# A change to a kernel

A Trainium2 kernel in raw Bass. Each change is traced through the code before it is run; then its result is given, and at the end why.

## The inputs

From the reference program:

~~~python
D_MODEL = 1024
BATCH = 1
SEQ = 256
DEPTH = 2
N_MIXERS = 2
N_A_LAYERS = (DEPTH + 1) // 2
N_B_LAYERS = DEPTH // 2
S5_WIDTH = D_MODEL // 2
S5_GROUP = 16
S5_GROUPS = S5_WIDTH // S5_GROUP
S5_STATE = 64
DT_MIN = 0.001
DT_MAX = 0.1
SB_HEAD_DIM = 64
SB_HEADS = D_MODEL // SB_HEAD_DIM
Q_BLOCK = 128
D_FF = 7 * D_MODEL // 2
N_EXPERTS = 8
TOP_K = 2
NORM_EPS = 1e-6
kernel_name = "hybrid_s5_stickbreaking_moe_sandwich_adaln"
_drawn_inputs = setup_inputs
def setup_inputs(seed: int = 0) -> dict:
    key = jax.random.key(seed)
    ks = jax.random.split(key, 24)
    f32 = jnp.float32
    def nrm(k, shape, std):
        return std * jax.random.normal(k, shape, f32)
    d, w, g, p, hh = D_MODEL, S5_WIDTH, S5_GROUPS, S5_STATE, S5_GROUP
    return {
        "x": nrm(ks[0], (BATCH, SEQ, d), 1.0),
        "c": nrm(ks[1], (BATCH, d), 1.0),
        "ada_w": nrm(ks[2], (DEPTH, d, 6 * d), d ** -0.5),
        "ada_b": nrm(ks[3], (DEPTH, 6 * d), 0.02),
        "norm_g": 1.0 + nrm(ks[4], (DEPTH, 4, d), 0.02),
        "s5_w_in": nrm(ks[5], (N_A_LAYERS, d, w), d ** -0.5),
        "s5_lambda_re": -0.5 + nrm(ks[6], (N_A_LAYERS, g, p), 0.01),
        "s5_lambda_im": math.pi * jnp.arange(p, dtype=f32) + nrm(ks[7], (N_A_LAYERS, g, p), 0.01),
        "s5_b_re": nrm(ks[8], (N_A_LAYERS, g, p, hh), (2.0 * hh) ** -0.5),
        "s5_b_im": nrm(ks[9], (N_A_LAYERS, g, p, hh), (2.0 * hh) ** -0.5),
        "s5_c_re": nrm(ks[10], (N_A_LAYERS, g, hh, p), 0.5 ** 0.5),
        "s5_c_im": nrm(ks[11], (N_A_LAYERS, g, hh, p), 0.5 ** 0.5),
        "s5_d": nrm(ks[12], (N_A_LAYERS, g, hh), 1.0),
        "s5_log_step": jax.random.uniform(ks[13], (N_A_LAYERS, g), f32,
                                          math.log(DT_MIN), math.log(DT_MAX)),
        "s5_w_out": nrm(ks[14], (N_A_LAYERS, w, 2 * d), w ** -0.5),
        "sb_w_qkv": nrm(ks[15], (N_B_LAYERS, d, 3 * d), d ** -0.5),
        "sb_w_out": nrm(ks[16], (N_B_LAYERS, d, d), d ** -0.5),
        "ffn_w_gate_up": nrm(ks[17], (N_A_LAYERS, d, 2 * D_FF), d ** -0.5),
        "ffn_w_down": nrm(ks[18], (N_A_LAYERS, D_FF, d), D_FF ** -0.5),
        "moe_w_router": nrm(ks[19], (N_B_LAYERS, d, N_EXPERTS), d ** -0.5),
        "moe_b_router": nrm(ks[20], (N_B_LAYERS, N_EXPERTS), 0.01),
        "moe_w_gate_up": nrm(ks[21], (N_B_LAYERS, N_EXPERTS, d, 2 * D_FF), d ** -0.5),
        "moe_w_down": nrm(ks[22], (N_B_LAYERS, N_EXPERTS, D_FF, d), D_FF ** -0.5),
    }
def setup_inputs(seed=0):
    import zlib
    import numpy as np
    out = dict(_drawn_inputs(seed))
    spreads = {}
    factors = {}
    for name, (base, spread) in spreads.items():
        noise = np.random.default_rng([zlib.crc32(name.encode()), seed]).standard_normal(out[name].shape)
        drawn = base * np.exp(spread * noise) if base else spread * noise
        out[name] = __import__('jax').numpy.asarray(drawn.astype(out[name].dtype))
    for name, factor in factors.items():
        out[name] = (out[name] * factor).astype(out[name].dtype)
    return out
~~~

## The kernel

This version passes the check below. Parts that the changes do not touch are left out, as marked.

~~~python
import math
from contextlib import ExitStack
import concourse.bass as bass
from concourse import mybir
F32 = mybir.dt.float32
F32R = mybir.dt.float32r
I32 = mybir.dt.int32
U32 = mybir.dt.uint32
ALU = mybir.AluOpType
ACT = mybir.ActivationFunctionType
AX = mybir.AxisListType
P = 128
D = 1024
KD = D // P
# ... lines 15 to 17 left out
NBLK = W5 // P
HG = 16
NS = 64
TPB = 4
NT = NBLK * TPB
# ... lines 23 to 26 left out
NE = 8
# ... lines 28 to 37 left out
G_BANK, U_BANK, T_BANK, S_BANK, Y_BANK = 0, 1, 2, 3, 4
# ... lines 39 to 73 left out
    return N_MOE + {2: 3, 3: 4, 4: 2}.get(g, g)
def pair_turn(p, what, f):
    return p * (PER_PAIR // RING) + pair_place(what, f) // RING
# ... lines 77 to 89 stand in the diff
            return ctx.enter_context(nc.sbuf_tensor(name, shape, dt))
        def sem(name):
            return ctx.enter_context(nc.semaphore(name))
        ps = ctx.enter_context(nc.psum_tensor("ps", [P, 8, 512], F32))
        x_sb = sb("x_sb", [P, TT, D])
        hn = sb("hn", [P, TT, D])
        ident = sb("ident", [P, P])
        ones = sb("ones", [P, P])
        tri = sb("tri", [P, 2 * P])
        incl, strict = tri[:, 0:P], tri[:, P:2 * P]
# ... lines 100 to 113 stand in the diff
        with ExitStack() as first:
            ring, hT, gg, junk, tbuf, arena = (first.enter_context(nc.sbuf_tensor(name, shape, F32)) for name, shape in (
                ("ring", [P, RING, GRAN]), ("hT", [P, KD, SEQ]), ("gg", [P, D]), ("junk", [P, D]), ("tbuf", [P, D]),
                ("arena", [P, ARENA])))
        with ExitStack() as second:
            def sb2(name, shape):
                return second.enter_context(nc.sbuf_tensor(name, shape, F32))
# ... lines 121 to 125 left out
        with ExitStack() as third:
            def sb3(name, shape):
                return third.enter_context(nc.sbuf_tensor(name, shape, F32))
# ... lines 129 to 137 left out
        def view(at, shape):
            n = math.prod(shape)
            names = [f"d{i}" for i in range(len(shape))]
            ap = arena[:, at:at + n]
            if len(shape) == 1:
                return ap
            return ap.rearrange(f"p ({' '.join(names)}) -> p {' '.join(names)}",
                                **{k: v for k, v in zip(names, shape)})
        class Place:
            def __init__(self):
                self.at = 0
            def __call__(self, *shape):
                v = view(self.at, shape)
# ... lines 151 to 154 left out
        resp = pl(2, NT, CHUNK + 1, 32)
        toep = pl(TPB, NBLK, P)
        at_u = pl.at
        uT = pl(NT, NC)
        cosT, sinT, magT = pl(NT, NC), pl(NT, NC), pl(NT, NC)
# ... lines 160 to 167 stand in the diff
        yT = hT[:, 0:NBLK, :]
        u_raw = hn[:, 0, :].rearrange("p (b j c) -> p b j c", b=NBLK, j=CHUNK)
        yg = cosT
        lags = tbuf[:, 0:896].rearrange("p (b k h) -> p b k h", b=NBLK, k=2 * CHUNK - 1)
        skips = tbuf[:, 896:1024].rearrange("p (b h) -> p b h", b=NBLK)
        same = rows[:, 512:544]
# ... lines 174 to 177 left out
        silu_ff = junk[:, :].rearrange("p (c n) -> p c n", c=2)
# ... lines 179 to 205 left out
        sg2 = c32[:, :, :].rearrange("p a b -> p (a b)")
# ... lines 207 to 211 left out
        scT2 = gw_flat[:, 0:SEQ]
        g2 = gw_flat[:, SEQ:SEQ + TT * W2].rearrange("p (t n) -> p t n", n=W2)
        gw2 = ysb_flat[:, 0:TT * 3 * P].rearrange("p (t n) -> p t n", n=3 * P)
# ... lines 215 to 224 stand in the diff
        part_out, mod_ps, mod_out, mod_done = sem("part_out"), sem("mod_ps"), sem("mod_out"), sem("mod_done")
        ss_done, rs_done, ry_done, xn_done, hT_ps, hT_act, hT_dve = (
            sem("ss_done"), sem("rs_done"), sem("ry_done"), sem("xn_done"), sem("hT_ps"), sem("hT_act"), sem("hT_dve"))
        x_new, ys_done, yw_done, diag_done, gg_ps = sem("x_new"), sem("ys_done"), sem("yw_done"), sem("diag_done"), sem("gg_ps")
# ... lines 229 to 236 stand in the diff
            sem("v_ps"), sem("rot_done"), sem("resp_dve"), sem("state_done"), sem("resp_done"), sem("toep_ps"),
            sem("toep_done"), sem("y5_ps"))
        gelu_done, wo_ps, sig_done, glu_done = sem("gelu_done"), sem("wo_ps"), sem("sig_done"), sem("glu_done")
        gate1_done, up1_done = sem("gate1_done"), sem("up1_done")
        silu_done, act_done, tr_done, aT_done = sem("silu_done"), sem("act_done"), sem("tr_done"), sem("aT_done")
        whi_done, wlo_done, xhi_done, xlo_done, ahi_done = (
            sem("whi_done"), sem("wlo_done"), sem("xhi_done"), sem("xlo_done"), sem("ahi_done"))
        qk_done, v_out, zsize_done = sem("qk_done"), sem("v_out"), sem("zsize_done")
        q_xhi, q_xlo, q_whi, q_wlo, q_half, plain_done = (
            sem("q_xhi"), sem("q_xlo"), sem("q_whi"), sem("q_wlo"), sem("q_half"), sem("plain_done"))
        z_ps, exp_done, ln_done, sp_done, spm_done = (
            sem("z_ps"), sem("exp_done"), sem("ln_done"), sem("sp_done"), sem("spm_done"))
        sfx_ps, wexp_done, w_done, o_ps, o_done = (
            sem("sfx_ps"), sem("wexp_done"), sem("w_done"), sem("o_ps"), sem("o_done"))
        lg_ps, lmax_done, pexp_done, sel_done, rank_ps, route_done = (
            sem("lg_ps"), sem("lmax_done"), sem("pexp_done"), sem("sel_done"), sem("rank_ps"), sem("route_done"))
        weighted_done, xe_dve = sem("weighted_done"), sem("xe_dve")
        pick_done, onehot_done, xe_ps, xe_act, st_ps, st_done = (
            sem("pick_done"), sem("onehot_done"), sem("xe_ps"), sem("xe_act"), sem("st_ps"), sem("st_done"))
        ysb_act, ysb_dve, sc_ps, sc_done = sem("ysb_act"), sem("ysb_dve"), sem("sc_ps"), sem("sc_done")
        m_silu, m_act, m_tr, m_aT = sem("m_silu"), sem("m_act"), sem("m_tr"), sem("m_aT")
        t_gate, t_up, t_down, t_silu, t_act, t_tr, t_aT = (
            sem("t_gate"), sem("t_up"), sem("t_down"), sem("t_silu"), sem("t_act"), sem("t_tr"), sem("t_aT"))
        h0_read, a3_done = sem("h0_read"), sem("a3_done")
        tables_done, first_x, first_ps = sem("tables_done"), sem("first_x"), sem("first_ps")
        xe1_ps, xe1_done = sem("xe1_ps"), sem("xe1_done")
        pick2_done, onehot2_done, xe2_ps, xe2_scaled, xe2_done = (
# ... lines 264 to 281 stand in the diff
        MODS_OF = ((0, 0), (0, 6), (1, 0), (1, 6))
        def pcol(i):
            return par[:, i, :]
# ... lines 285 to 290 left out
        def g_cols(s, post):
            return cols[:, C_G:C_G + 64].rearrange("p (k r) -> p k r", r=8)[:, :, 2 * s + post]
# ... lines 293 to 304 left out
        def turned(s, k):
            dst, src = hT[:, k, :], ps[:, Y_BANK + k // 2, 256 * (k % 2):256 * (k % 2) + 256]
# ... lines 307 to 387 left out
        def _(sp):
            def load(n, dst, src, turn=None):
                turn = n // RING if turn is None else turn
                above(sp, used[n % RING], turn)
                sp.dma_start(dst, src).then_inc(landed[n % RING], 16)
            def cols512(w, at):
                return w[:, at:at + 512].rearrange("(k p) n -> p k n", p=P)
# ... lines 395 to 401 stand in the diff
                load_ada(0, r)
            wait_landed(sp, ada_place(0, 2))
            load(N_WIN, gran8(N_WIN), cols512(s5_w_in[0], 0))
            for r in range(4, 8):
                load_ada(0, r)
            for h in range(2):
                load(WOUT_PLACES[h], gran4(WOUT_PLACES[h]),
                     s5_w_out[0][:, D * h:D * h + D].rearrange("(k p) n -> p k n", p=P))
            for r in range(8, MODS):
                load_ada(0, r)
            load(ff_place(0), gran8(ff_place(0)), cols512(ffn_w_gate_up[0], 0))
# ... lines 413 to 445 left out
            sp.wait_ge(route_done, 1)
# ... lines 447 to 463 left out
            for tt in range(TT):
                sp.wait_ge(x_new, 7 + tt)
                sp.dma_start(out[0][P * tt:P * tt + P, :], x_sb[:, tt, :]).then_inc(out_written, 16)
            sp.wait_ge(out_written, 16 * TT)
        @block.gpsimd
        def _(pool):
            count = [0]
            def link(ins):
                count[0] += 1
                ins.then_inc(pool_step, 1)
                pool.wait_ge(pool_step, count[0])
            link(pool.memset(ones[:, :], 1.0))
            pool.affine_select(out=ident[:, :], in_=ones[:, :], compare_op=ALU.is_equal, fill=0.0, base=0,
                               pattern=[[-1, P]], channel_multiplier=1).then_inc(consts_done, 1)
            pool.affine_select(out=incl[:, :], in_=ones[:, :], compare_op=ALU.is_ge, fill=0.0, base=0,
                               pattern=[[-1, P]], channel_multiplier=1).then_inc(consts_done, 1)
            pool.affine_select(out=strict[:, :], in_=ones[:, :], compare_op=ALU.is_gt, fill=0.0, base=0,
                               pattern=[[1, P]], channel_multiplier=-1).then_inc(consts_done, 1)
# ... lines 482 to 484 left out
            pool.affine_select(out=pairs[:, :], in_=pairs[:, :], compare_op=ALU.is_ge, fill=0.0, base=63,
                               pattern=[[64, 2]], channel_multiplier=-1).then_inc(consts_done, 1)
            pool.iota(steps[:, :], [[1, SEQ]], base=0, channel_multiplier=0,
                      allow_small_or_imprecise_dtypes=True).then_inc(consts_done, 1)
            link(pool.memset(half[:, :], -0.5))
            pool.wait_ge(consts_done, 5)
# ... lines 491 to 496 left out
            def mod_bias(layer, lo, hi, subs):
                pool.wait_ge(mod_out, (MODS * layer + hi) // 2)
                m = modc[:, layer, lo:hi, :]
                ins = pool.tensor_tensor(m, m, adab[:, :, MODS * layer + lo:MODS * layer + hi].rearrange("p j r -> p r j"),
# ... lines 501 to 503 left out
                    return
                link(ins)
                for s in subs:
# ... lines 507 to 513 stand in the diff
                link(pool.tensor_tensor(lane_sum, lane_sum, ident[:, 64:64 + NE], ALU.add))
                pool.tensor_tensor(lane_sum, lane_sum, ident[:, 96:96 + NE], ALU.add).then_inc(tables_done, 1)
            def expert_tables():
                pool.memset(scT, 0.0).then_inc(st_done, 1)
# ... lines 518 to 520 left out
                for i, w in enumerate((32, 64)):
                    pool.tensor_copy(slots[:, i, 0:P].rearrange("p (g s) -> p g s", s=w),
                                     steps[:, 0:w].unsqueeze(1).to_broadcast([P, P // w, w])).then_inc(tables_done, 1)
                pool.tensor_copy(slots[:, 2, 0:P], steps[:, 0:P]).then_inc(tables_done, 1)
                pool.tensor_copy(slots[:, 2, P:].rearrange("p (g s) -> p g s", s=32),
# ... lines 526 to 533 stand in the diff
            mod_bias(0, 4, 6, ())
            for s in range(4):
                if s:
                    inverse_norm(s, ss_done, rs_done, 0, 8)
# ... lines 538 to 548 left out
                if s == 2:
                    router_lanes()
                if s == 0:
# ... lines 552 to 572 stand in the diff
                    if s == 0:
                        act.wait_ge(x_in, 16)
                    else:
# ... lines 576 to 578 left out
            def hT_evict(s, parts=(0, 1, 4, 5)):
                act.wait_ge(mod_done, s + 1)
                for k in parts:
                    act.wait_ge(hT_ps, 4 * s + k // 2 + 1)
                    dst, src = turned(s, k)
                    act.activation(dst, src, ACT.Identity, bias=shift_col(s, k), scale=scale_c[:, s, k:k + 1]
# ... lines 585 to 597 left out
            def ada_part(i):
                for r in (0, 1):
                    wait_used(act, ada_place(i // 6, 2 * (i % 6) + r))
                act.activation(part(i), ps[:, ada_bank(i), :], ACT.Copy).then_inc(part_out, 1)
# ... lines 602 to 606 left out
            def wv_out(lo, hi):
                for m in range(lo, hi):
                    i, q = divmod(m, TPB)
                    act.wait_ge(bt_ps, m + 1)
                    act.activation(wv[:, i, TPB * q:TPB * q + TPB, :].rearrange("p t n -> p (t n)"), ps[:, 2 + m % 2, :],
                                   ACT.Copy).then_inc(wv_done, 1)
# ... lines 613 to 619 left out
            def u_out(h):
                act.wait_ge(up_ps, h + 1)
                act.wait_ge(bs_done, 2)
# ... lines 623 to 632 left out
            def y_out(h):
                act.wait_ge(yp_ps, h + 1)
                act.activation(yT[:, 2 * h:2 * h + 2, :].rearrange("p b (c j) -> p b j c", j=CHUNK),
                               ps[:, 4 + h, :].rearrange("p (b j c) -> p b j c", b=2, j=CHUNK), ACT.Copy
                               ).then_inc(gelu_done, 1)
            def w_round(g, half):
                if g < PER_EXPERT:
                    wait_landed(act, ff_place(g))
                    if g >= 2:
# ... lines 642 to 661 stand in the diff
            ada_mod(1)
            wv_out(0, 4)
            hT_evict(0)
# ... lines 665 to 667 left out
            act.activation(sinT, sinT, ACT.Sin, scale=SIN_SCALE).then_inc(table_done, 1)
            act.activation(cosT, cosT, ACT.Sin, scale=SIN_SCALE).then_inc(table_done, 1)
            act.wait_ge(blank_done, 2)
            act.wait_ge(ct_done, 8)
            for i in range(2):
                for g in range(2):
                    r = slice(NS * g, NS * g + NS)
                    act.activation(resp[r, i, :, 0, HG * g:HG * g + HG], cT[r, i], ACT.Copy).then_inc(resp_done, 1)
# ... lines 676 to 679 left out
            act.activation(lags[:, :, CHUNK - 1:, :].rearrange("p b k h -> p b (k h)"),
                           ps[:, 3, :].rearrange("p (b n) -> p b n", b=NBLK), ACT.Copy).then_inc(lags_done, 1)
# ... lines 682 to 713 left out
            def a_round(q, ch):
                act.wait_ge(tr_done, q + 1)
                act.activation(aT_hi[:, ch, :, :].rearrange("p k n -> p (k n)").bitcast(F32R),
                               ps[:, T_BANK if ch else U_BANK, :], ACT.Copy).then_inc(ahi_done, 1)
# ... lines 718 to 758 left out
            def q_x(half):
                k = slice(4 * half, 4 * half + 4)
                act.activation(x_hi[:, k, :].bitcast(F32R), hT[:, k, :], ACT.Copy).then_inc(q_xhi, 1)
            def q_round(h):
# ... lines 763 to 769 left out
                act.activation(half_q(h).bitcast(F32R), ff_half(gran(N_QKV + n), half), ACT.Copy).then_inc(q_whi, 1)
# ... lines 771 to 775 left out
            def qk_out(r):
                wait_used(act, N_QKV + r)
                base = 0 if r % 2 else Y_BANK
                act.activation((qT if r < 2 else kT)[:, 4 * (r % 2):4 * (r % 2) + 4, :], ps[:, base:base + 4, 0:256],
                               ACT.Copy, scale=-DH ** -0.5 if r < 2 else 1.0).then_inc(qk_done, 1)
# ... lines 781 to 786 left out
            for h in range(HEADS // 2 + 1):
                b = h % 2
                if h < HEADS // 2:
# ... lines 790 to 794 left out
                    act.activation(z_e[:, b], z_e[:, b], ACT.Exp, scale=-1.0).then_inc(exp_done, 1)
# ... lines 796 to 816 left out
            def gathered_out(e, skipped=False):
                act.wait_ge(xe_ps, 3 * e + 1)
                for k in range(KD // 2):
                    ins = act.activation(xe[:, k, :], ps[:, G_BANK, P * k:P * k + P], ACT.Identity,
                                         bias=shift_col(3, k), scale=scale_c[:, 3, k:k + 1])
# ... lines 822 to 825 left out
                for k in range(KD):
                    ins = act.activation(xt[:, k, :], ps[:, S_BANK, TAIL * k:TAIL * k + TAIL], ACT.Identity,
                                         bias=shift_col(3, k), scale=scale_c[:, 3, k:k + 1])
                ins.then_inc(xe_act, 1)
            for k in range(KD):
                act.wait_ge(xe_ps, k // 3 + 1)
                act.activation(xe[:, k, :], gathered_first(k)[:, 0:P], ACT.Identity, bias=shift_col(3, k),
                               scale=scale_c[:, 3, k:k + 1]).then_inc(first_x, 1)
            for k in range(KD):
                ins = act.activation(xt[:, k, :], gathered_first(k)[:, P:P + TAIL], ACT.Identity, bias=shift_col(3, k),
                                     scale=scale_c[:, 3, k:k + 1])
# ... lines 837 to 856 left out
            def next_out(e, skipped):
                act.wait_ge(xe_ps, 3 * e + 3)
                for k in range(3):
                    ins = act.activation(xe[:, k, :], gathered(k)[:, 0:P], ACT.Identity, bias=shift_col(3, k),
                                         scale=scale_c[:, 3, k:k + 1])
# ... lines 862 to 867 left out
                    ins = act.activation(xt[:, k, :], gathered(k)[:, P:P + TAIL], ACT.Identity, bias=shift_col(3, k),
                                         scale=scale_c[:, 3, k:k + 1])
# ... lines 870 to 877 left out
            def turned_second(p, b, width):
                act.wait_ge(n_tr, p * FB + b + 1)
                dst, src = turned2(T_BANK, aT2, width)
# ... lines 881 to 952 left out
            def pair_light(p):
# ... lines 954 to 960 left out
                for f in range(FB):
# ... lines 962 to 964 left out
                    dst, src = turned2(G_BANK, aT[:, 0], W2)
# ... lines 966 to 984 left out
            with act.Else():
                with nc.Fori(0, NE, engines=[act.engine], hint_back_edge=True) as e:
# ... lines 987 to 993 left out
                    def narrow(passes):
# ... lines 995 to 1013 left out
                        def turned_item(f, ch, width):
# ... lines 1015 to 1019 left out
                            src = ps[:, T_BANK, 0:4 * width].rearrange("p (c r n) -> p r c n", r=shares, n=width)
# ... lines 1021 to 1030 left out
                    def whole(tail):
                        plain = [] if tail else [gate_at(f) for f in range(FB)]
                        def w_round(h):
# ... lines 1034 to 1037 left out
                            if h >= 3:
                                before, part = divmod(h - 3, 2)
# ... lines 1040 to 1066 left out
                        for half in range(2):
                            act.wait_ge(xe_act, 2 * e + 2)
                            act.wait_ge(xe_dve, e + 1)
                            act.activation(x3_hi[:, 4 * half:4 * half + 4, :].bitcast(F32R), xe[:, 4 * half:4 * half + 4, :],
                                           ACT.Copy).then_inc(xhi_done, 1)
# ... lines 1072 to 1094 left out
        def _(dve):
            count = [0]
            def link(ins):
                count[0] += 1
                ins.then_inc(dve_step, 1)
                dve.wait_ge(dve_step, count[0])
# ... lines 1101 to 1124 left out
            def hT_evict(s):
                dve.wait_ge(mod_done, s + 1)
                for k in (2, 3, 6, 7):
                    dve.wait_ge(hT_ps, 4 * s + k // 2 + 1)
                    dst, src = turned(s, k)
# ... lines 1130 to 1145 left out
            def gate_copy(s):
                dve.wait_ge(gg_ps, s + 1)
                src = ps[:, 0:4:3, :] if s == 1 else ps[:, 6:8, :] if s == 0 else ps[:, 2:4, :] if s == 2 else ps[:, 0:2, :]
                dve.tensor_copy(gg[:, :].rearrange("p (a b) -> p a b", a=2), src).then_inc(gg_done, 1)
                dve.wait_ge(gg_done, s + 1)
# ... lines 1151 to 1168 left out
            def angles():
# ... lines 1170 to 1185 left out
                stt(magT, steps[:, 0:NC].unsqueeze(1).to_broadcast([P, NT, NC]), 0.0,
                    pcol(MAG4).unsqueeze(2).to_broadcast([P, NT, NC]), ALU.is_gt, ALU.mult).then_inc(dve_step, 1)
# ... lines 1188 to 1193 left out
            def complex_blocks(dst, done, powers, terms, ops):
                for i in range(2):
                    a, b = terms[i]
                    step(dve.tensor_tensor(wide(junk), by_power(powers[0]), by_channel(a), ALU.mult))
                    link(dve.tensor_tensor(wide(tbuf), by_power(powers[1]), by_channel(b), ALU.mult))
                    for g in range(2):
                        r = slice(NS * g, NS * g + NS)
                        ins = dve.tensor_tensor(dst(i)[r, :, :, HG * g:HG * g + HG], wide(junk)[r], wide(tbuf)[r], ops[i])
                        if g == 0:
                            step(ins)
                        else:
# ... lines 1205 to 1220 stand in the diff
            p1 = 6.28125
            p2 = 0.0019350051879882812
            p3 = TWO_PI - p1 - p2
# ... lines 1224 to 1257 left out
            def times(dst, src, n, by):
                (dr, di), (sr, si) = ((par[:, i:i + n, :] for i in pair) for pair in (dst, src))
                br, bi = (pcol(i).unsqueeze(1).to_broadcast([P, n, NT]) for i in by)
# ... lines 1261 to 1264 left out
                link(dve.tensor_tensor(dr, si, br, ALU.mult))
                link(dve.tensor_tensor(di, di, dr, ALU.add))
                link(dve.tensor_tensor(dr, ta, tb, ALU.subtract))
# ... lines 1268 to 1273 stand in the diff
            angles()
            dve.wait_ge(blank_done, 2)
            dve.wait_ge(ct_done, 8)
            complex_blocks(lambda i: resp[:, i, :, 1:CHUNK + 1, :], resp_dve, (LR, LI),
                           ((cT[:, 0], cT[:, 1]), (cT[:, 1], cT[:, 0])), (ALU.add, ALU.subtract))
            dve.memset(lags[:, :, 0:CHUNK - 1, :], 0.0).then_inc(resp_dve, 1)
            dve.wait_ge(ct_done, 4)
            dve.tensor_tensor(skips, same.unsqueeze(1).to_broadcast([P, NBLK, 32]),
                              cols[:, C_D:C_D + NBLK].unsqueeze(2).to_broadcast([P, NBLK, 32]), ALU.mult
# ... lines 1283 to 1324 left out
            for i in range(4):
                tt, n = divmod(i, 2)
                dve.wait_ge(sig_done, i + 1)
                dve.tensor_tensor(hn[:, tt, 512 * n:512 * n + 512], ps[:, 2 * i, :],
                                  junk[:, 512 * (i % 2):512 * (i % 2) + 512], ALU.mult).then_inc(glu_done, 1)
# ... lines 1330 to 1838 left out
                add_scattered(NE, 2 * tt + 1)
                dve.wait_ge(sc_done, 4 * NE + 6 + 2 * tt)
                scaled_y(tt, macc[:, tt, :])
# ... lines 1842 to 1862 stand in the diff
                    for n in places:
                        wait_landed(pe, n)
                    above(pe, mod_out, i - 1)
                for k in range(lo, hi):
                    for j in range(4):
                        r, part_k = divmod(j, 2)
                        ins = pe.matmul(ps[32 * j:32 * j + 32, ada_bank(i), :], c32[:, 4 * part_k + k, :],
                                        gran8(places[r])[:, 4 * part_k + k, :], start=k == 0, stop=k == 3,
                                        tile_position=(0, 32 * j))
# ... lines 1872 to 1879 left out
            def transpose_x(s):
                for tt in range(TT):
                    pe.wait_ge(xn_done, 2 * s + tt + 1)
                    for k in range(KD):
                        ins = pe.transpose(ps[:, Y_BANK + k // 2, 256 * (k % 2) + P * tt:256 * (k % 2) + P * tt + P],
                                           hn[:, tt, P * k:P * k + P], ident[:, :])
# ... lines 1886 to 1890 left out
            def gate_row(s):
                pe.wait_ge(diag_done, s + 1)
                for n in range(2):
# ... lines 1894 to 1907 stand in the diff
            ada(1)
            ada_fold(1)
            pe.wait_ge(ct_done, 8)
            for m in range(8):
                i, q = divmod(m, TPB)
                pe.wait_ge(bs_done, i + 1)
                above(pe, wv_done, m - 1)
                for t in range(TPB):
                    ins = pe.transpose(ps[:, 2 + m % 2, P * t:P * t + P],
                                       bs[:, i, TPB * q + t, :, :].rearrange("p d h -> p (d h)"), ident[:, :])
                ins.then_inc(bt_ps, 1)
# ... lines 1919 to 1927 left out
            for h in range(2):
                pe.wait_ge(ur_done, h + 1)
                dst = ps[:, 6 + h, :].rearrange("p (b t c) -> p b t c", b=2, t=TPB)
                for t in range(TPB):
                    for d in range(CHUNK):
                        ins = pe.matmul(dst[32 * d:32 * d + 32, :, t, :], ident[:, 32 * t:32 * t + 32],
                                        u_raw[:, 2 * h:2 * h + 2, CHUNK - 1 - d, :], start=True, stop=True,
                                        tile_position=(0, 32 * d))
                ins.then_inc(up_ps, 1)
            def chunk_sums(h):
                pe.wait_ge(u_done, h + 1)
                if h == 0:
                    pe.wait_ge(wv_done, 8)
# ... lines 1941 to 1979 left out
            def output_rows(h):
                pe.wait_ge(yg_done, h + 1)
                dst = ps[:, 4 + h, :].rearrange("p (b j c) -> p b j c", b=2, j=CHUNK)
                src = yg[:, 8 * h:8 * h + 8, :].rearrange("p (b t) c -> p b t c", b=2)
# ... lines 1984 to 2003 left out
            for i in range(4):
# ... lines 2005 to 2007 left out
                if i == 3:
                    pe.wait_ge(gg_done, 1)
# ... lines 2010 to 2317 left out
            def shared(dst, x, weights, width):
                shares, cols = P // width, 4 * width
                for k in range(KD):
                    for r in range(shares):
                        ins = pe.matmul(dst[width * r:width * r + width, 0:cols], x[:, k, 0:width],
                                        weights[:, k, cols * r:cols * r + cols], start=k == 0, stop=k == KD - 1,
                                        tile_position=(0, width * r))
# ... lines 2325 to 2530 left out
            with pe.Else():
                pe.wait_ge(xe_act, 2)
                scatter(0, 1)
                with nc.Fori(0, NE, engines=[pe.engine], hint_back_edge=True) as e:
# ... lines 2535 to 2543 left out
                    def narrow(passes):
# ... lines 2545 to 2557 left out
                        def product(bank, ch, weights, width):
                            shares = P // width
                            cols = 4 * width
# ... lines 2561 to 2631 left out
                    def whole(tail):
# ... lines 2633 to 2711 left out
                        def turn_tail(f):
                            pe.wait_ge(t_act, tails + f + 1)
                            pe.transpose(ps[:, S_BANK, TAIL_T:TAIL_T + P], at_sb, ident[:, :]).then_inc(t_tr, 1)
# ... lines 2715 to 2737 left out
                            if g == down_at(FB - 2):
                                turn_main(FB - 1)
                                gather(e + 1, True)
# ... lines 2741 to 2755 stand in the diff
        args.append(nc.dram_tensor(f"in_{name}_dram", a.shape, mybir.dt.from_np(a.dtype), kind="ExternalInput").ap())
    args.append(nc.dram_tensor("out_dram", (1, SEQ, D), F32, kind="ExternalOutput").ap())
    program(nc, *args)
    r = run_bass_kernel_spmd(nc, [arrays], core_ids=[0])
    return r.results[0]["out_dram"]
~~~

## The check

Each version is built for the chip and then run in the instruction-level simulator with its race detector on. The run must end, and the outputs must be finite and agree with the reference within bounds. A version can fail by a data race, a semaphore race, a deadlock, NaN or inf, wrong values, a read of memory that it has not written, or a refusal by the build. The simulator fills memory that was never written with NaN and refuses most reads of bytes that still belong to an earlier tile.

## Change 1, to the kernel above

~~~diff
--- before.py
+++ after.py
@@ -77,13 +77,16 @@
 CHUNK = 4
 NC = SEQ // CHUNK
 assert PER_EXPERT % RING == 0
+C_C, C_LRE, C_LIM, C_LS, C_D, C_G = 0, 8, 24, 40, 56, 60
+C_ADAB = 124
+C_ROUTER = C_ADAB + 96
+COLUMNS = C_ROUTER + KD * NE
 def ada_place(layer, r):
     return ADA_PLACES[layer][r]
 def ff_place(g):
     return N_FFN + g if g else N_FFN0
-def program(nc, x, c, ada_w, ada_b, norm_g, s5_w_in, s5_lambda_re, s5_lambda_im, s5_b_re, s5_b_im,
-            s5_c_re, s5_c_im, s5_d, s5_log_step, s5_w_out, sb_w_qkv, sb_w_out, ffn_w_gate_up,
-            ffn_w_down, moe_w_router, moe_b_router, moe_w_gate_up, moe_w_down, out):
+def program(nc, x, ada_w, s5_w_in, s5_w_out, sb_w_qkv, sb_w_out, ffn_w_gate_up, ffn_w_down, moe_b_router,
+            moe_w_gate_up, moe_w_down, columns, s5_cb, out):
     ctx = ExitStack()
     with ctx:
         def sb(name, shape, dt=F32):
@@ -100,14 +103,15 @@
         pairs = sb("pairs", [P, 2])
         steps = sb("steps", [P, SEQ])
         half = sb("half", [P, 1])
-        cols = sb("cols", [P, 128])
+        small = sb("small", [P, COLUMNS])
+        cols = small[:, 0:C_ADAB]
+        adab = small[:, C_ADAB:C_ROUTER].rearrange("p (j r) -> p j r", j=4)
+        wr_sb = small[:, C_ROUTER:COLUMNS].rearrange("p (k n) -> p k n", k=KD)
         c32 = sb("c32", [P, KD, 32])
-        adab = sb("adab", [P, 4, 24])
         modc = sb("modc", [P, 2, MODS, 4])
         scale_c = sb("scale_c", [P, 4, KD])
         gate_c = sb("gate_c", [P, 4, KD])
         stat = sb("stat", [P, 16])
-        wr_sb = sb("wr_sb", [P, KD, NE])
         br_sb = sb("br_sb", [1, NE])
         cnt_i = sb("cnt_i", [1, 5, NE], I32)
         turn_i = sb("turn_i", [1, NE + 2], I32)
@@ -160,8 +164,7 @@
         par = pl(42, NT)
         cT = pl(2, NT, HG)
         rows = pl(640)
-        c_raw = view(at_u, (2, NBLK, NS))
-        b_raw = view(at_u + 2 * NBLK * NS, (2, NT, HG))
+        b_raw = view(at_u, (2, NT, HG))
         bs = ring[:, RING - 2, :].rearrange("p (i t d h) -> p i t d h", i=2, t=NT, d=CHUNK)
         wv = ring[:, RING - 1, :].rearrange("p (i t n) -> p i t n", i=2, t=NT)
         state = [hn[:, i, :].rearrange("p (t c) -> p t c", t=NT) for i in range(2)]
@@ -215,10 +218,9 @@
         ysb4 = ysb_flat.rearrange("p (a n) -> p a n", n=512)
         landed = [sem(f"landed{i}") for i in range(RING)]
         used = [sem(f"used{i}") for i in range(RING)]
-        params_in, x_in, router_in = sem("params_in"), sem("x_in"), sem("router_in")
+        params_in, cb_in, x_in, router_in = sem("params_in"), sem("cb_in"), sem("x_in"), sem("router_in")
         out_written, consts_done = sem("out_written"), sem("consts_done")
-        cols_ready, cols_ps, cols_done, silu_c_done, gg_done = (
-            sem("cols_ready"), sem("cols_ps"), sem("cols_done"), sem("silu_c_done"), sem("gg_done"))
+        c32_done, silu_c_done, gg_done = sem("c32_done"), sem("silu_c_done"), sem("gg_done")
         dve_step = sem("dve_step")
         pool_step = sem("pool_step")
         gate_in = sem("gate_in")
@@ -229,8 +231,7 @@
         u_ps, u_done = sem("u_ps"), sem("u_done")
         turn_ready, trig1_done = sem("turn_ready"), sem("trig1_done")
         angle_done, table_done, blank_done = sem("angle_done"), sem("table_done"), sem("blank_done")
-        ct_ps, ct_done, bs_done, bt_ps, wv_done = (
-            sem("ct_ps"), sem("ct_done"), sem("bs_done"), sem("bt_ps"), sem("wv_done"))
+        ct_done, bs_done, bt_ps, wv_done = sem("ct_done"), sem("bs_done"), sem("bt_ps"), sem("wv_done")
         ur_done, up_ps, yg_done, yp_ps = sem("ur_done"), sem("up_ps"), sem("yg_done"), sem("yp_ps")
         lags_ps, lags_done = sem("lags_ps"), sem("lags_done")
         v_ps, rot_done, resp_dve, state_done, resp_done, toep_ps, toep_done, y5_ps = (
@@ -264,18 +265,10 @@
             sem("pick2_done"), sem("onehot2_done"), sem("xe2_ps"), sem("xe2_scaled"), sem("xe2_done"))
         first_act, first_dve, gate3_done = sem("first_act"), sem("first_dve"), sem("gate3_done")
         n_silu, n_act, n_tr, n_aT = sem("n_silu"), sem("n_act"), sem("n_tr"), sem("n_aT")
-        r_c = rows[0:KD, 0:P]
-        r_lam = rows[0:NT, 128:384].rearrange("p (a n) -> p a n", a=2)
-        r_ls = rows[0:NT, 384:386]
-        r_lsb = rows[0:NT, 512:640].rearrange("p (a n) -> p a n", a=2)
-        r_d = junk[0:NBLK, 512:640]
-        r_g = tbuf[0:8, :]
-        r_b = junk[0:24, 0:512]
         def part(i):
             return rows[:, 0:512] if i < 4 else tbuf[:, 512 * (i % 2):512 * (i % 2) + 512]
         def ada_bank(i):
             return 2 if i == 8 else i % 2
-        C_C, C_LRE, C_LIM, C_LS, C_D, C_G = 0, 8, 24, 40, 56, 60
         (STEP, XM, THETA, KTURN, TURN, COST, SIN1, COS1, MAG, DEN, FHI, FLO,
          T0, T1, T2, T3, MAG2, MAG4) = range(18)
         LR, LI, QR, QI, TA, TB = range(18, 42, 4)
@@ -395,7 +388,6 @@
             def load_ada(layer, r):
                 n = ada_place(layer, r)
                 load(n, gran8(n), cols512(ada_w[layer], 512 * r))
-            sp.wait_ge(params_in, 16 * 13)
             for r in range(4):
                 if r >= 2:
                     wait_landed(sp, ada_place(0, r - 2))
@@ -507,7 +499,8 @@
                     link(pool.tensor_scalar(scale_c[:, s, :], mods(s, 1), 1.0, None, ALU.add))
                     pool.tensor_tensor(scale_c[:, s, :], scale_c[:, s, :], g_cols(s, 0), ALU.mult).then_inc(mod_done, 1)
             def router_lanes():
-                pool.wait_ge(router_in, 32)
+                pool.wait_ge(params_in, 16)
+                pool.wait_ge(router_in, 16)
                 link(pool.memset(wr_wide.rearrange("p k n -> p (k n)"), 0.0))
                 pool.tensor_copy(wr_wide[:, :, 0:NE], wr_sb[:, :, :]).then_inc(tables_done, 1)
                 link(pool.tensor_tensor(lane_sum, ident[:, 0:NE], ident[:, 32:32 + NE], ALU.add))
@@ -526,8 +519,8 @@
                                  steps[:, P:P + 32].unsqueeze(1).to_broadcast([P, 4, 32])).then_inc(tables_done, 1)
                 pool.memset(rcol[:, NE, :], -1.0).then_inc(tables_done, 1)
             pool.memset(ring[:, RING - 2, :], 0.0).then_inc(blank_done, 1)
+            pool.memset(resp.rearrange("p i t d h -> p (i t d h)"), 0.0).then_inc(blank_done, 1)
             inverse_norm(0, ss_done, rs_done, 0, 8)
-            pool.memset(resp.rearrange("p i t d h -> p (i t d h)"), 0.0).then_inc(blank_done, 1)
             for i in range(2):
                 pool.memset(stat[:, 2 + i:3 + i], 0.0).then_inc(landed[RING - 2 + i], 16)
             mod_bias(0, 0, 4, (0,))
@@ -552,21 +545,10 @@
                     mod_bias(0, 6, 10, (1,))
         @block.scalar
         def _(act):
-            act.dma_start(r_c, c.rearrange("a (k n) -> (a k) n", n=P)).then_inc(params_in, 16)
-            act.dma_start(r_lam[:, 0, :], s5_lambda_re[0].rearrange("(t g) n -> t (g n)", g=2)).then_inc(params_in, 16)
-            act.dma_start(r_lam[:, 1, :], s5_lambda_im[0].rearrange("(t g) n -> t (g n)", g=2)).then_inc(params_in, 16)
-            act.dma_start(r_ls, s5_log_step[0].rearrange("(t g) -> t g", g=2)).then_inc(params_in, 16)
-            act.dma_start(r_d, s5_d[0].rearrange("(b g) h -> b (g h)", b=NBLK)).then_inc(params_in, 16)
-            act.dma_start(r_g, norm_g.rearrange("a b n -> (a b) n")).then_inc(params_in, 16)
-            act.dma_start(r_b, ada_b.rearrange("l (r n) -> (l r) n", n=512)).then_inc(params_in, 16)
+            act.dma_start(small[:, :], columns).then_inc(params_in, 16)
             act.dma_start(x_sb[:, :, :], x[0].rearrange("(t p) d -> p t d", p=P)).then_inc(x_in, 16)
-            for i, w in enumerate((s5_b_re, s5_b_im)):
-                for g in range(2):
-                    act.dma_start(b_raw[NS * g:NS * g + NS, i], w[0].rearrange("(t g) n h -> g n t h", g=2)[g]
-                                  ).then_inc(params_in, 16)
-            for i, w in enumerate((s5_c_re, s5_c_im)):
-                act.dma_start(c_raw[:, i], w[0].rearrange("(b g) h n -> (g h) b n", b=NBLK)).then_inc(params_in, 16)
-            act.dma_start(wr_sb[:, :, :], moe_w_router[0].rearrange("(k p) n -> p k n", p=P)).then_inc(router_in, 16)
+            act.dma_start(cT.rearrange("p i t h -> p (i t h)"), s5_cb[0]).then_inc(cb_in, 16)
+            act.dma_start(b_raw.rearrange("p i t h -> p (i t h)"), s5_cb[1]).then_inc(cb_in, 16)
             act.dma_start(br_sb[:, :], moe_b_router).then_inc(router_in, 16)
             def pre_stats(s):
                 for tt in range(TT):
@@ -642,20 +624,16 @@
                         wait_used(act, ff_place(g - 2))
                     act.activation(ff_half(w_hi[:, g % 2, :], half).bitcast(F32R), ff_half(gran(ff_place(g)), half),
                                    ACT.Copy).then_inc(whi_done, 1)
+            act.wait_ge(params_in, 16)
+            act.activation(cols[:, 0:KD], cols[:, 0:KD], ACT.Silu).then_inc(silu_c_done, 1)
             pre_stats(0)
-            act.wait_ge(cols_done, 1)
-            act.activation(cols[:, 0:KD], cols[:, 0:KD], ACT.Silu).then_inc(silu_c_done, 1)
             act.wait_ge(turn_ready, 1)
             act.activation(pcol(SIN1), pcol(TURN), ACT.Sin, scale=SIN_SCALE).then_inc(trig1_done, 1)
             act.activation(pcol(COS1), pcol(COST), ACT.Sin, scale=SIN_SCALE).then_inc(trig1_done, 1)
             for a in range(0, P, 32):
                 act.activation(same[a:a + 32, :], ident[a:a + 32, a:a + 32], ACT.Copy).then_inc(ct_done, 1)
-            act.wait_ge(ct_ps, 1)
-            for i in range(2):
-                c_t = ps[:, 2 + i, :].rearrange("p (t g h) -> p t g h", g=2, h=HG)
-                for g in range(2):
-                    r = slice(NS * g, NS * g + NS)
-                    act.activation(cT[r, i], c_t[r, :, g, :], ACT.Copy, scale=-1.0 if i else 1.0).then_inc(ct_done, 1)
+            act.wait_ge(cb_in, 32)
+            act.activation(cT[:, 1], cT[:, 1], ACT.Copy, scale=-1.0).then_inc(ct_done, 4)
             ada_part(0)
             ada_mod(0)
             ada_part(1)
@@ -1205,16 +1183,11 @@
                             ins.then_inc(done, 1)
                     dve.wait_ge(dve_step, count[0])
                     dve.wait_ge(done, i + 1)
-            dve.wait_ge(params_in, 16 * 13)
-            dve.tensor_copy(r_lsb, r_ls.unsqueeze(2).to_broadcast([NT, 2, NS])).then_inc(cols_ready, 1)
-            dve.wait_ge(cols_ps, 2)
-            link(dve.tensor_copy(cols[:, 0:124], ps[:, 0, 0:124]))
-            dve.tensor_copy(adab[:, :, :], ps[:, 1, 0:96].rearrange("p (a b) -> p a b", a=4)).then_inc(cols_done, 1)
-            dve.wait_ge(cols_done, 1)
+            dve.wait_ge(params_in, 16)
             lre, lim, ls = (cols[:, a:a + NT] for a in (C_LRE, C_LIM, C_LS))
             exp_small(pcol(STEP), ls)
             dve.wait_ge(silu_c_done, 1)
-            dve.tensor_copy(c32[:, :, :], cols[:, 0:KD].unsqueeze(2).to_broadcast([P, KD, 32])).then_inc(cols_done, 1)
+            dve.tensor_copy(c32[:, :, :], cols[:, 0:KD].unsqueeze(2).to_broadcast([P, KD, 32])).then_inc(c32_done, 1)
             link(dve.tensor_tensor(pcol(THETA), lim, pcol(STEP), ALU.mult))
             link(dve.tensor_scalar(pcol(KTURN), pcol(THETA), 1 / TWO_PI, MAGIC, ALU.mult, ALU.add))
             link(dve.tensor_scalar(pcol(KTURN), pcol(KTURN), MAGIC, None, ALU.subtract))
@@ -1268,6 +1241,7 @@
             times((LR + 2, LI + 2), (LR, LI), 2, (LR + 1, LI + 1))
             times((QR + 1, QI + 1), (LR, LI), 3, (QR, QI))
             dve.wait_ge(blank_done, 1)
+            dve.wait_ge(cb_in, 32)
             complex_blocks(lambda i: bs[:, i], bs_done, (QR, QI),
                            ((b_raw[:, 0], b_raw[:, 1]), (b_raw[:, 1], b_raw[:, 0])), (ALU.subtract, ALU.add))
             hT_evict(0)
@@ -1842,21 +1816,7 @@
             new_x(3)
         @block.tensor
         def _(pe):
-            def columns(dst, src, n):
-                return pe.transpose(dst, src, ident[0:n, 0:n])
             pe.wait_ge(consts_done, 5)
-            pe.wait_ge(cols_ready, 1)
-            columns(ps[:, 0, C_C:C_C + KD], r_c, KD)
-            columns(ps[:, 0, C_LRE:C_LRE + NT], r_lam[:, 0, :], NT)
-            columns(ps[:, 0, C_LIM:C_LIM + NT], r_lam[:, 1, :], NT)
-            columns(ps[:, 0, C_LS:C_LS + NT], rows[0:NT, 512:640], NT)
-            columns(ps[:, 0, C_D:C_D + NBLK], r_d, NBLK)
-            for k in range(KD):
-                ins = columns(ps[:, 0, C_G + 8 * k:C_G + 8 * k + 8], r_g[:, P * k:P * k + P], 8)
-            ins.then_inc(cols_ps, 1)
-            for j in range(4):
-                ins = columns(ps[:, 1, 24 * j:24 * j + 24], r_b[:, P * j:P * j + P], 24)
-            ins.then_inc(cols_ps, 1)
             def ada(i, lo=0, hi=4):
                 places = [ada_place(i // 6, 2 * (i % 6) + r) for r in (0, 1)]
                 if lo == 0:
@@ -1894,14 +1854,7 @@
                     ins = pe.matmul(ps[:, (6 + n, 3 * n, 2 + n, n)[s], :], ones[:, :], tbuf[:, 512 * n:512 * n + 512],
                                     start=True, stop=True)
                 ins.then_inc(gg_ps, 1)
-            for i in range(2):
-                for b in range(NBLK):
-                    for g in range(2):
-                        ins = pe.matmul(ps[NS * g:NS * g + NS, 2 + i, P * b:P * b + P], c_raw[:, i, b, :], ident[:, :],
-                                        start=True, stop=True, tile_position=(0, NS * g))
-            ins.then_inc(ct_ps, 1)
-            pe.wait_ge(cols_done, 1)
-            pe.wait_ge(cols_done, 2)
+            pe.wait_ge(c32_done, 1)
             ada(0)
             transpose_x(0)
             ada_fold(0)
@@ -2741,15 +2694,30 @@
                     by_kind(whole, narrow)
                     scatter(e + 1)
                 gate_row(3)
-_INS = ["x", "c", "ada_w", "ada_b", "norm_g", "s5_w_in", "s5_lambda_re", "s5_lambda_im", "s5_b_re", "s5_b_im",
-        "s5_c_re", "s5_c_im", "s5_d", "s5_log_step", "s5_w_out", "sb_w_qkv", "sb_w_out", "ffn_w_gate_up",
-        "ffn_w_down", "moe_w_router", "moe_b_router", "moe_w_gate_up", "moe_w_down"]
+_INS = ["x", "ada_w", "s5_w_in", "s5_w_out", "sb_w_qkv", "sb_w_out", "ffn_w_gate_up", "ffn_w_down", "moe_b_router",
+        "moe_w_gate_up", "moe_w_down", "columns", "s5_cb"]
+def laid_out(inputs):
+    import numpy as np
+    def by_state(a):
+        return a.reshape(NT, 2 * NS).T
+    lam = [by_state(inputs[f"s5_lambda_{part}"][0]) for part in ("re", "im")]
+    log_step = by_state(np.repeat(inputs["s5_log_step"][0][:, None], NS, axis=1))
+    skip = inputs["s5_d"][0].reshape(NBLK, P).T
+    gains = inputs["norm_g"].reshape(8, KD, P).transpose(2, 1, 0).reshape(P, 8 * KD)
+    bias = inputs["ada_b"].reshape(24, 4, P).transpose(2, 1, 0).reshape(P, 96)
+    router = inputs["moe_w_router"][0].reshape(KD, P, NE).transpose(1, 0, 2).reshape(P, KD * NE)
+    columns = np.concatenate([inputs["c"].reshape(KD, P).T, *lam, log_step, skip, gains, bias, router], axis=1)
+    c = [inputs[f"s5_c_{part}"][0].reshape(NT, 2, HG, NS).transpose(1, 3, 0, 2) for part in ("re", "im")]
+    b = [inputs[f"s5_b_{part}"][0].reshape(NT, 2, NS, HG).transpose(1, 2, 0, 3) for part in ("re", "im")]
+    s5_cb = np.stack([np.concatenate([w.reshape(P, NT * HG) for w in pair], axis=1) for pair in (c, b)])
+    return {**inputs, "columns": columns, "s5_cb": s5_cb}
 def kernel(**inputs):
     import numpy as np
     import concourse.bacc as bacc
     from concourse.bass_utils import run_bass_kernel_spmd
     nc = bacc.Bacc("TRN2", target_bir_lowering=False, num_devices=1)
     arrays, args = {}, []
+    inputs = laid_out(inputs)
     for name in _INS:
         a = np.ascontiguousarray(inputs[name])
         arrays[f"in_{name}_dram"] = a
~~~

### Trace

1. Hunks in order.
- Constants move up; `C_ADAB=124`, `C_ROUTER=220`, `COLUMNS=284` are added, and the signature of `program` shrinks.
- `small [P,284]` replaces `cols`, `adab` and `wr_sb`.
- `c_raw` goes; `b_raw` moves to `at_u`.
- Semaphores: `cb_in` and `c32_done` in; `cols_ready`, `cols_ps`, `cols_done` and `ct_ps` out.
- The row views `r_*` go.
- SP loses `wait_ge(params_in, 16 * 13)`.
- `router_lanes` waits `params_in` 16 and `router_in` 16.
- The Pool memset of `resp` moves before `inverse_norm`.
- The ACT DMAs shrink to five.
- On ACT, Silu moves before `pre_stats(0)`; the PSUM copies into `cT` become one in-place negation that adds 4 to `ct_done`.
- DVE loses the PSUM evictions and gains a `cb_in` wait.
- PE loses the transposes (banks 0, 1) and the C matmuls (banks 2, 3).
- The host gains `laid_out`.

2. Host layout. The widths are 8+16+16+16+4+64+96+64 = 284, and the parts start at 0, 8, 24, 40, 56, 60, 124 and 220, matching every constant. `gains` is `(8, KD, P)` transposed to `(P, KD, 8)`, so column 60+8k+r holds row r, as `g_cols` expects. `bias` is `(24,4,P)` to `(P,4,24)`, matching `adab`'s `(j r)`. `router` is `(P, KD, NE)`. All are the transposes the PE used to make.

3. C and B layout. `s5_b` is (32,64,16), reshaped to (16,2,64,16) and transposed to (2,64,16,16), giving partition 64g+n and free index 16t+h. `s5_c` is (16,2,16,64) transposed by (1,3,0,2) to the same order. Each half flattens to [128, 256], two make [128, 512], and `cT` and `b_raw` flatten to 2·16·16 = 512. The imaginary half of C is negated on chip, as the old `scale=-1.0 if i` did. `_INS` and the parameters of `program` list the same thirteen names in the same order. No mismatch here.

4. Is `b_raw` overwritten too early? It covers floats 0..511 of `uT` (16·64 = 1024). `u_out` says `act.wait_ge(bs_done, 2)` before its first write for either half, and `bs_done` reaches 2 only after the last block built from `b_raw`. That line closes it.

5. `cT`. DMA fills it with `cb_in`; ACT waits 32, the sum of both DMAs, then negates `cT[:, 1]`. `ct_done` gets four ones from `same`, then 4, total 8, which satisfies ACT, DVE and PE waits for 8. An increment above one from a compute instruction already appears in `pool.memset(stat...)...then_inc(landed[...], 16)`. ACT itself waits `ct_done` 8 before reading `cT[r, 1]`. DVE reads `b_raw` after `cb_in` 32. Ordered.

6. `small`. DVE waits `params_in` 16, the single DMA's full count. Silu works in place on columns 0..7, while DVE reads 8..55 and touches 0..7 only after `silu_c_done`. PE waits `c32_done`, which follows from DVE's `params_in` wait. Pool's reads of `adab` and `g_cols` come after `mod_out`, which comes from matmuls on `c32`. `router_lanes` waits directly. `router_in` now totals 16 and the printed wait is 16; any other waiter is in unprinted lines.

7. The moved `resp` memset. `resp` starts at arena offset 0 and overlaps neither `b_raw` nor `rows` nor `cT`. Its consumers wait `blank_done` 2. Can `blank_done` 1 be met by the `resp` memset before the `ring` memset is finished? An instruction completes only when all eight cores are done, and core k takes N+1 after its share of N, so the last core to finish N+1 has finished N; the count stays in issue order. DVE's wait for 1 therefore means the ring.

8. Silu before `pre_stats(0)`. `silu_c_done` no longer implies that `pre_stats(0)` is over. Does DVE overwrite scratch of `pre_stats` (body partly unprinted)? DVE's writes to `junk` and `tbuf` are in `complex_blocks`, whose powers come from SIN1 and COS1; those ACT instructions come after `pre_stats(0)` in ACT's FIFO. The data dependence through `trig1_done` keeps the order, though that DVE wait is not printed.

9. Removed waits on ACT. Previously ACT waited `cols_done` 1. That came from DVE after `cols_ps` 2, which came from PE after `pe.wait_ge(consts_done, 5)`. So everything on ACT after that wait was ordered after Pool's `affine_select` that writes `ident`. The new ACT sequence is `wait params_in 16`, Silu, `pre_stats(0)` (which prints `wait x_in 16`), `wait turn_ready 1`, SIN1, COS1, then
`act.activation(same[a:a + 32, :], ident[a:a + 32, a:a + 32], ACT.Copy)`.
That reads `ident` for a = 0, 32, 64 and 96. Which wait covers Pool's write?

10. Candidates. `params_in` and `x_in` are DMAs issued by ACT itself. `turn_ready` is DVE's: DVE now waits `params_in` 16, runs `exp_small`, waits `silu_c_done` (ACT again), then computes THETA and KTURN from `cols` and `par`. DVE's old tie to the constants was `cols_ps`, now removed. Its next printed tie to Pool is `dve.wait_ge(blank_done, 1)`, after the `times` calls. The angle path uses none of `ident`, `ones`, `steps`; part of it (1224–1257) is unprinted, so a wait there cannot be excluded, yet the old code needed none. `cb_in` is waited after the `same` copies and is a DMA anyway.

11. So Pool's write of `ident`, counted in `consts_done`, and ACT's read of `ident` have no printed path between them. The Trainium skill's overview says engines run in parallel and synchronize only through semaphores. Pool will often be finished by the time the parameter DMA lands, so the values may be right, but nothing guarantees it and a race detector examines the ordering.

12. Other uses of the constants. PE keeps its `consts_done` wait before `transpose_x`. DVE's `magT` reads `steps` after `blank_done`, which Pool increments only after `pool.wait_ge(consts_done, 5)`. Those are safe. PSUM: banks 0..3 lose early users, and `bt_ps` into 2 and 3 still waits `ct_done` 8. SP's removed wait protected no buffer: `load` keeps `above(sp, used...)`.

13. Weighing. Layout, counts and aliasing hold. The one fault found is the unordered read of `ident` by the `same` copies, left by removing the `cols_done` wait on ACT. The forecast is a data race between Pool and ACT on `ident`, with an unprinted wait as the remaining way to pass.

Verdict before the run: it fails with a data race (chance of passing: 21 in 100).

### Result

The version failed with a data race.

~~~text
RaceCondition: Single-core race (core 0)
READ(ident) without proper synchronization with prior op WRITE(ident) which is Pool instruction #7, but this READ is only synchronized with Pool instructions through #4.
Prior Instruction I-1473 :  PL TensorScalarAffineSelect wait:S[pool_step]>=1 out=[dt.float32@ident_set:[[128, 128], [1, 128]]] in=[R[Pool_zero], dt.float32@ones_set:[[128, 128], [1, 128]]] base=0 pattern=[[-1, 128]] channel_multiplier=1 compare_op=AluOpType.is_equal fill_value=nan  update:S[consts_done]++1
Current Instruction I-1622 : ACT Activation out=[dt.float32@arena_set+12960:[[13580, 32], [1, 32]]] in=[dt.float32@ident_set:[[128, 32], [1, 32]], 0, 1, 0] func=ActivationFunctionType.Copy  update:S[ct_done]++1
~~~

## Trying a fix

Steps 9 to 11 found this fault. The message's WRITE(ident), Pool #7 (I-1473), is the `affine_select` adding to `consts_done`; its READ(ident), I-1622, is a `same` copy adding to `ct_done`. ACT is ordered only through Pool #4. It needs its own `consts_done` wait before the copies.

~~~diff
--- before.py
+++ after.py
@@ -631,4 +631,5 @@
             act.activation(pcol(SIN1), pcol(TURN), ACT.Sin, scale=SIN_SCALE).then_inc(trig1_done, 1)
             act.activation(pcol(COS1), pcol(COST), ACT.Sin, scale=SIN_SCALE).then_inc(trig1_done, 1)
+            act.wait_ge(consts_done, 5)
             for a in range(0, P, 32):
                 act.activation(same[a:a + 32, :], ident[a:a + 32, a:a + 32], ACT.Copy).then_inc(ct_done, 1)
~~~

The wait puts all four `same` copies behind Pool's constants, with the count of 5 that PE and Pool already wait for. The printed Pool lines up to that count need nothing from ACT, and the old `cols_done` path held ACT behind the same point, so a deadlock is unlikely. The main risk is a second lost ordering in left-out lines, such as a read of `half` or a reuse of `junk` or `tbuf`, which this race would have hidden. Chance of passing: 82 in 100.

The patched version passed the check.

The pass confirms that `act.wait_ge(consts_done, 5)` cures the fault and that the race hid no second one in this check; the patched version was not run on a chip. The count also holds the `same` copies behind `incl`, `strict`, `pairs` and `steps`, though they read only `ident`. What is given up is the chance for those copies to overlap Pool's later constants. No line of the change is undone.

## Why change 1 failed

The deciding rule, from the Trainium skill's architecture page, is that engines run in parallel and synchronize only through semaphores. Before the change the order was indirect: PE ran `pe.wait_ge(consts_done, 5)` and raised `cols_ps`, DVE waited for it and raised `cols_done`, and ACT waited for that. A chip is exposed too: ACT may read `ident` before Pool has written it, though whether a given run loses that race was not tested.

The trace in hindsight. The forecast was right, and steps 9 to 11 decided it.

One remark is false: step 2 ends with "All are the transposes the PE used to make", but the router weights never went through PE; the old code loaded them by a rearranged DMA straight into `wr_sb`. The forecast does not rest on it. Step 10's claim that the angle path "uses none of `ident`, `ones`, `steps`" rested partly on left-out lines, since the body of `exp_small` is not printed either. Step 8's origin of the powers is likewise partly unseen. Its remark that "DVE's writes to `junk` and `tbuf` are in `complex_blocks`" is false as worded: `lags` and `skips` are views of `tbuf`, and DVE writes both outside `complex_blocks`. Those writes come after both `complex_blocks` calls in DVE's program, so the forecast does not rest on the remark.

The patched version keeps the new layout, `ct_done` by 4, the moved memset and the early Silu, and the patch adds no wait on DVE beyond those of the change, so for this check the doubts of steps 2 to 8 are closed.

To carry over. When removed parameter staging takes cross-engine waits with it, list for each engine which earlier writes those waits also covered indirectly, such as constants built by another engine, and find a remaining semaphore path before each read.
